# A change to a kernel

A Trainium2 kernel in raw Bass. Each change is traced through the code before it is run; then its result is given, and at the end why.

## The inputs

From the reference program:

~~~python
D_MODEL = 1024
BATCH = 1
SEQ = 1024
DEPTH = 2
GLA_HEADS = 4
GLA_DK = 64
GLA_DV = 128
GLA_GATE_RANK = 16
GLA_TAU = 16.0
GLA_CHUNK = 64
MLA_HEADS = 4
MLA_NOPE = 128
MLA_ROPE = 64
MLA_V = 128
MLA_Q_RANK = 256
MLA_KV_RANK = 128
ROPE_THETA = 10000.0
ATTN_BLOCK = 128
D_GLA = GLA_HEADS * GLA_DV
D_MLA = MLA_HEADS * MLA_V
D_MIX = D_GLA + D_MLA
D_FF = 4 * D_MODEL
N_MOD = 6
RMS_EPS = 1e-6
IN_SIZES = (GLA_HEADS * GLA_DK, GLA_HEADS * GLA_DK, D_GLA, D_GLA, GLA_GATE_RANK,
            MLA_Q_RANK, MLA_KV_RANK, MLA_ROPE)
D_IN = sum(IN_SIZES)
DEPTH_2 = 1
CHUNK = 64
EPS = 1e-6
D_MIX_2 = D_MODEL
HEAD_DIM = 64
A_WIDTH = 3 * D_MIX_2 // 8
A_HEADS = A_WIDTH // HEAD_DIM
A_BLOCK = 128
B_WIDTH = 3 * D_MIX_2 // 8
B_HEADS = B_WIDTH // HEAD_DIM
CONV_WIDTH = 4
LRU_C = 8.0
C_WIDTH = D_MIX_2 - A_WIDTH - B_WIDTH
C_GROUP_DIM = 16
C_GROUPS = C_WIDTH // C_GROUP_DIM
C_STATE = 64
OFF_A_U = 0
OFF_A_V = OFF_A_U + A_WIDTH
OFF_B_X = OFF_A_V + A_WIDTH
N_GROUPS = 4
TOP_K = 2
def setup_inputs(seed=0):
    out = dict(first_inputs(seed))
    for name, value in second_inputs(seed + 1).items():
        if name != "x":
            out[name + "_2"] = value
    return out
def setup_inputs(seed=0):
    import zlib
    import numpy as np
    out = dict(_drawn_inputs(seed))
    spreads = {}
    factors = {'gla_out_norm': 5.075,
     'q_a_norm': 8.0,
     'kv_a_norm': 7.131,
     'q_norm_nope': 8.0,
     'k_norm_nope': 8.0,
     'q_norm_rope': 8.0,
     'k_norm_rope': 8.0,
     'norm_mix_g_2': 4.18,
     'a_v_norm_g_2': 8.0,
     'a_spatial_b_2': 8.0,
     'b_conv_b_2': 4.822,
     'b_rg_b_2': 8.0,
     'b_ig_b_2': 8.0,
     'c_a_re_2': 8.0,
     'c_glu_b_2': 8.0,
     'mix_out_norm_g_2': 5.119,
     'norm_ffn_g_2': 4.619,
     'router_group_b_2': 7.712,
     'router_expert_b_2': 23.343,
     'final_norm_g_2': 8.302}
    for name, (base, spread) in spreads.items():
        noise = np.random.default_rng([zlib.crc32(name.encode()), seed]).standard_normal(out[name].shape)
        drawn = base * np.exp(spread * noise) if base else spread * noise
        out[name] = jnp.asarray(drawn.astype(out[name].dtype))
    for name, factor in factors.items():
        out[name] = (out[name] * factor).astype(out[name].dtype)
    return out
~~~

## The kernel

This version passes the check below. Parts that the changes do not touch are left out, as marked.

~~~python
import numpy as np
import concourse.bass as bass
from concourse import mybir
ALU = mybir.AluOpType
ACT = mybir.ActivationFunctionType
AX = mybir.AxisListType
F32 = mybir.dt.float32
F32R = mybir.dt.float32r
I32 = mybir.dt.int32
P = 128
S, D, DEPTH = 1024, 1024, 2
NT, KC = S // P, D // P
GH, DK, DV, GR = 4, 64, 128, 16
MH, NOPE, ROPE, MV, QR, KVR = 4, 128, 64, 128, 256, 128
HALF_ROPE = ROPE // 2
D_FF = 4 * D
FFC = D_FF // 256
# ... lines 18 to 30 left out
CW, CGD = 256, 16
# ... lines 32 to 43 left out
K_ID, K_ONE = 0, P
# ... lines 45 to 77 left out
    def up(self, *key, by=1):
        self.n += by
        self.k.values[(self.name, *key)] = self.n
        return self.sem, by
    def dma(self, *key):
        return self.up(*key, by=16)
    def at(self, *key):
        if self.k.known:
            return self.sem, self.k.known[(self.name, *key)]
        return self.sem, 1
# ... lines 88 to 97 left out
    def up(self):
        return self.steps.up(self.steps.n)
# ... lines 100 to 102 left out
    def wait_ge(self, *counts):
        for sem, value in counts:
            if self.seen.get(sem.name, 0) < value:
                self.seen[sem.name] = value
                self.api.wait_ge(sem, value)
class Area:
    def __init__(self, arena, at=0):
        self.arena, self.at = arena, at
    def skip(self, n):
        self.at += n
    def take(self, *shape):
        n = int(np.prod(shape))
        view = self.arena[:, self.at:self.at + n]
        self.at += n
        assert self.at <= ARENA, self.at
        return shaped(view, shape)
class Views:
    pass
def shaped(view, shape):
    names = " ".join(f"d{i}" for i in range(len(shape)))
    if len(shape) > 1:
        view = view.rearrange(f"p ({names}) -> p {names}", **{f"d{i}": w for i, w in enumerate(shape) if i})
    return view
def spread(ap, *shape):
    return ap.broadcast_to(list(shape))
def at(i, n=P):
    return slice(i * n, (i + 1) * n)
def flat(ap):
    return ap.rearrange("p a n -> p (a n)")
class Kit:
    def __init__(self, nc, dram, known):
        self.nc, self.d, self.known, self.values = nc, dram, known, {}
        self.S = Signals(self)
# ... lines 136 to 140 left out
        self.ps = [self.psum[:, b, :] for b in range(8)]
        self.weights = self.memory("weight_ring", 4 * 2048)[:].rearrange("p (a b) -> p a b", b=2048)
        self.const = nc.alloc_sbuf_tensor("const", [P, K_END], F32)
        self.arena = self.memory("arena", ARENA)
# ... lines 145 to 147 left out
        self.cond = nc.alloc_sbuf_tensor("cond", [P, KC], F32)
        self.cos = nc.alloc_sbuf_tensor("cos", [P, NT, HALF_ROPE], F32)
        self.sin = nc.alloc_sbuf_tensor("sin", [P, NT, HALF_ROPE], F32)
        self.mod = nc.alloc_sbuf_tensor("mod", [P, DEPTH, 2, 2, KC], F32)
        self.gate = nc.alloc_sbuf_tensor("gate", [P, 2, D], F32)
        self.small = nc.alloc_sbuf_tensor("small", [P, 1024], F32)
    def memory(self, name, words):
        self.starts[name] = -(-self.nc.sbuf_base // 32) * 32
        return self.nc.alloc_sbuf_tensor(name, [P, words], F32)
    def rounded(self, view):
        name, words = view.tensor.name, int(np.prod(view.shape[1:]))
        key = (name, view.offset, words)
        if key not in self.twins:
            self.twins[key] = self.nc.alloc_sbuf_tensor_at(f"{name}_r{len(self.twins)}", [P, words], F32R,
                                                           offset=self.starts[name] + 4 * view.offset)
        return bass.AP(self.twins[key], 0, ((words, P), *view.ap[1:]))
    def c(self, at, n=P):
        return self.const[:, at:at + n]
# ... lines 166 to 169 left out
    def mm(self, out, pairs, start=True, stop=True):
        for n, (lhs, rhs) in enumerate(pairs):
            i = self.nc.tensor.matmul(out, lhs, rhs, start=start and n == 0, stop=stop and n == len(pairs) - 1)
        return i
    def split_mm(self, out, quads, start=True, stop=True):
        return self.mm(out, [p for lh, ll, rh, rl in quads for p in ((lh, rh), (lh, rl), (ll, rh))], start, stop)
# ... lines 176 to 202 left out
def pool_rsqrt(k, out, total, width):
    G = k.pool
    k.nc.gpsimd.tensor_scalar(out, total, 1.0 / width, EPS, ALU.mult, ALU.add).then_inc(*G.up())
    G.wait_ge(G.last)
    return k.nc.gpsimd.tensor_tensor(out, out, k.minus_half(out.shape[1]), ALU.pow)
def sp_setup(k):
    nc, d, S_ = k.nc, k.d, k.S
# ... lines 210 to 212 left out
    V = k.setup = Views()
    n = NT * HALF_ROPE
    A = Area(k.arena, 30720)
    V.pos, V.angle = A.take(NT), A.take(n)
    V.tmp = [[A.take(n), A.take(n)] for _ in range(2)]
def dve_condition(k):
    nc, S_, D_ = k.nc, k.S, k.dve
# ... lines 220 to 225 left out
    v.tensor_tensor(k.cond[:], k.cond[:], f, ALU.mult).then_inc(*S_.setup_dve.up("cond"))
    D_.wait_ge(S_.setup_dve.at("cond"))
def dve_angles(k):
    nc, S_, D_, V = k.nc, k.S, k.dve, k.setup
# ... lines 230 to 239 left out
    nc, S_, A_, V = k.nc, k.S, k.act, k.setup
# ... lines 241 to 246 left out
PIECE = 512
def ada_part(i):
    return i // 6, i % 6 // 2, i % 2
class AdaPlace:
    def __init__(self, k, name, slots, at_, pieces):
        self.name, self.slots, self.pieces = name, slots, pieces
        A = Area(k.arena, at_)
        self.acc, self.bias = [A.take(PIECE) for _ in range(2)], [A.take(PIECE) for _ in range(2)]
    def w(self, n):
        return shaped(self.slots[n % len(self.slots)], (4, PIECE))
def ada_views(k):
    words = lambda at_: k.arena[:, at_:at_ + 2048]
    ring = [k.weights[:, n, :] for n in range(4)]
    k.ada = {0: AdaPlace(k, "first", [words(2048 * n) for n in range(4)] + ring, 26624, (0, 1, 2, 3))}
    spots = [words(n) for n in (16640, 18688, 32768, 34816)]
# ... lines 262 to 268 stand in the diff
def ada_bias_arrived(k, n):
    return k.S.ada_bias0 if n % 2 == 0 else k.S.ada_bias1
def sp_ada_half(k, place, l, n):
    nc, S_, E, d = k.nc, k.S, k.sp, k.d
    i, half, slots = place.pieces[n // 2], n % 2, len(place.slots)
    if n >= slots:
        E.wait_ge(S_.ada_dve.at("half", l, place.pieces[(n - slots) // 2], n % 2))
    cols = at(i, PIECE)
    w = d["w_ada"][l].rearrange("(k p) n -> p k n", p=P)
    if half == 0:
        if n >= 4:
            E.wait_ge(S_.ada_dve.at("half", l, place.pieces[n // 2 - 2], 0))
# ... lines 281 to 288 left out
def dve_ada_half(k, place, l, n):
    S_, E = k.S, k.dve
    i, half, b = place.pieces[n // 2], n % 2, n // 2 % 2
    acc, w = place.acc[b], place.w(n)
# ... lines 293 to 297 left out
    for c in range(4):
# ... lines 299 to 303 left out
        ins = k.nc.vector.scalar_tensor_tensor(acc, w[:, c, :], k.cond[:, 4 * half + c:4 * half + c + 1], before, ALU.mult, ALU.add)
        ins.then_inc(*(E.up() if c < 3 else S_.ada_dve.up("half", l, i, half)))
def pe_ada_sum(k, place, l, m):
    S_, E = k.S, k.pe
    i = place.pieces[m]
    acc, what = place.acc[m % 2], ada_part(i)[1]
# ... lines 310 to 312 left out
    if what == 2:
        ins = k.mm(k.ps[7], [(k.c(K_ONE), acc)])
    else:
        for j in range(4):
            ins = k.mm(k.ps[7][:, j:j + 1], [(acc[:, at(j)], k.c(K_ONE, 1))])
    ins.then_inc(*S_.ada_pe.up("sum", l, i))
def dve_ada_take(k, place, l, m):
    S_, E, v = k.S, k.dve, k.nc.vector
    i = place.pieces[m]
    part, what, n = ada_part(i)
    E.wait_ge(S_.ada_pe.at("sum", l, i))
    if what == 2:
        ins = v.tensor_copy(k.gate[:, part, at(n, PIECE)], k.ps[7])
    else:
# ... lines 327 to 332 stand in the diff
    nc.sync.dma_start(V.bias[0:1], d["b_ada"][l][at(u)].rearrange("(o n) -> o n", o=1)).then_inc(*S_.unit_in.dma())
    nc.sync.dma_start(V.w, d["w_ada"][l].rearrange("(k p) n -> p k n", p=P)[:, :, at(u)]).then_inc(*S_.unit_in.dma(l, u))
# ... lines 335 to 366 stand in the diff
        sp_ada_half(k, k.ada[0], 0, n)
# ... lines 368 to 379 left out
    V = k.mix = Views()
    ring = Area(k.weights.rearrange("p a b -> p (a b)"))
    V.kT, V.val = ring.take(MH, S), ring.take(NT, MH * MV)
    A = Area(k.arena, 8192)
    V.w_qk, V.w_am, V.w_v, V.w_o = A.take(KC, 512), A.take(KC, GR + 448), A.take(KC, 512), A.take(KC, 512)
    V.rt = A.take(2, MH + 1, HALF_ROPE)
    A = Area(k.arena, 0)
    V.decay, V.ql, V.kl = A.take(LEVELS, 2, P), A.take(LEVELS, 2, P), A.take(LEVELS, 2, P)
    V.attn, V.qh, V.kn = A.take(GH, P), A.take(MH * (NOPE + ROPE)), A.take(MH * NOPE)
    V.pe_in, V.pe_rot, V.eb = A.take(MH + 1, ROPE), A.take(MH + 1, ROPE), A.take(2, P)
    A = Area(k.arena, 24576)
    V.xt, V.xn = A.take(D), A.take(D)
    V.go, V.vt, V.o, V.o_sq = (A.take(GH * DV) for _ in range(4))
    V.hT, V.wkv_up = A.take(KC, P), A.take(MH * (NOPE + MV))
    V.qk, V.ga, V.z, V.la, V.b = A.take(4, P), A.take(P), A.take(2, P), A.take(2, P), A.take(2, P)
    V.ebl, V.m_q = A.take(2, P), A.take(QR + KVR)
    V.wq_up, V.w_gate, V.qe = A.take(2, MH * (NOPE + ROPE)), A.take(GH * DK), A.take(2, P)
    V.kd, V.kdn, V.state, V.mT, V.q_out = A.take(2, P), A.take(2, P), A.take(2, 2 * DV), A.take(3, P), A.take(MH, P)
    A = Area(k.arena, 36864)
    V.kpeT, V.qpe_out = A.take(S), A.take(MH, P)
    k.kT, k.kpeT, k.val = V.kT, V.kpeT, V.val
    V.tmp = k.scratch[:, 0:MH * (NOPE + ROPE)]
    g = k.small
    V.qa_g, V.kva_g, V.qn_g, V.kn_g, V.bg, V.out_g = g[:, 0:2], g[:, 2:3], g[:, 3:4], g[:, 4:5], g[:, 5:7], g[:, 8:8 + DV]
    V.pe_g = g[:, 256:256 + (MH + 1) * ROPE].rearrange("p (h r) -> p h r", r=ROPE)
    V.q3, V.t3, V.kn3, V.o3, V.go3 = (x.rearrange("p (h n) -> p h n", h=MH) for x in (V.qh, V.tmp, V.kn, V.o, V.go))
    V.attn4 = V.attn.rearrange("p (a g) n -> p a g n", a=2)
# ... lines 407 to 409 left out
    S_ = k.S
# ... lines 411 to 417 left out
    S_ = k.S
# ... lines 419 to 421 left out
def sp_gains(k, l):
    nc, S_, V, d = k.nc, k.S, k.mix, k.d
# ... lines 424 to 426 left out
    s.dma_start(V.out_g, d["gla_out_norm"][l].partition_broadcast(P)).then_inc(*S_.gains_in.dma())
    for h in range(MH + 1):
        gain = d["q_norm_rope" if h < MH else "k_norm_rope"][l]
        s.dma_start(V.pe_g[:, h, :], gain.partition_broadcast(P)).then_inc(*S_.gains_in.dma(l))
def sp_mixer_weights(k, l):
    nc, S_, E, V, d = k.nc, k.S, k.sp, k.mix, k.d
    wi = d["w_in"][l].rearrange("(k p) n -> p k n", p=P)
    if l > 0:
        E.wait_ge(S_.ff_pe.at("up", l - 1, FFC - 1, 3))
    nc.sync.dma_start(V.w_am, wi[:, :, C_A:]).then_inc(*S_.w_am_in.dma(l))
    nc.sync.dma_start(V.w_qk, wi[:, :, 0:512]).then_inc(*S_.w_qk_in.dma(l))
    nc.sync.dma_start(V.wq_up, d["w_q_up"][l].rearrange("(k p) n -> p k n", p=P)).then_inc(*S_.up_in.dma())
    nc.sync.dma_start(V.w_gate[0:GR], d["w_gate_up"][l]).then_inc(*S_.up_in.dma())
    nc.sync.dma_start(V.w_o, wi[:, :, C_O:C_O + 512]).then_inc(*S_.w_o_in.dma(l))
    nc.sync.dma_start(V.w_v, wi[:, :, C_V:C_V + 512]).then_inc(*S_.w_v_in.dma(l))
    if l > 0:
        E.wait_ge(S_.ff_pe.at("down", l - 1, FFC - 2, NT - 1, 1))
    nc.sync.dma_start(V.wkv_up, d["w_kv_up"][l]).then_inc(*S_.up_in.dma(l))
def sp_first_x(k, l):
    nc, S_, E, V = k.nc, k.S, k.sp, k.mix
    if l > 0:
        E.wait_ge(x_stored(k, 0).at(l - 1))
    nc.sync.dma_start(V.xt, x_of(k, l)[at(0), :]).then_inc(*S_.x_in.dma(l, 0))
def sp_next_x(k, l, t):
    nc, S_, E, V = k.nc, k.S, k.sp, k.mix
# ... lines 452 to 455 left out
def sp_mixer(k, l):
    nc, S_, E, V, d = k.nc, k.S, k.sp, k.mix, k.d
    sp_next_x(k, l, 1)
    for t in range(NT):
        if t + 2 < NT:
            sp_next_x(k, l, t + 2)
        E.wait_ge(S_.mix_act.at("q", l, t), S_.mix_act.at("qpe", l, t))
# ... lines 463 to 466 left out
def pool_mixer(k, l):
    nc, S_, E, V, st = k.nc, k.S, k.pool, k.mix, k.stat
    gp, out = nc.gpsimd, S_.mix_pool
    E.wait_ge(S_.mix_act.at("sq_x", l, 0))
    pool_rsqrt(k, st[:, 1:2], st[:, 0:1], D).then_inc(*out.up("x", l, 0))
    before_mixer(k, E, l)
    gp.memset(V.state, 0.0).then_inc(*out.up("zero", l))
    for t in range(NT):
# ... lines 475 to 487 stand in the diff
        pool_rsqrt(k, st[:, 24:28], st[:, 24:28], DV).then_inc(*out.up("o", l, t))
def pe_turn_x(k, l, t):
    S_, E, V = k.S, k.pe, k.mix
    E.wait_ge(S_.mix_dve.at("xn", l, t))
    for half in range(2):
        if t > 0:
            E.wait_ge(S_.mix_act.at("qk", l, t - 1), S_.mix_dve.at("z", l, t - 1))
        if t > 1:
            E.wait_ge(S_.mix_act.at("kpe", l, t - 2), S_.mix_act.at("kd", l, t - 2))
        k.turn4(k.ps[1 + half], V.xn, half).then_inc(*S_.mix_pe.up("turn_x", l, t, half))
def pe_ga(k, l, t):
    S_, E, V = k.S, k.pe, k.mix
    E.wait_ge(S_.mix_dve.at("h0", l, t), S_.mix_act.at("h1", l, t))
    if t == 0:
        E.wait_ge(S_.w_am_in.at(l))
    else:
        E.wait_ge(S_.mix_act.at("q_up", l, t - 1, 1))
    k.mm(k.ps[0][0:GR, 0:P], [(V.w_am[:, c, 0:GR], V.hT[:, c, :]) for c in range(KC)]).then_inc(*S_.mix_pe.up("ga", l, t))
def pe_qk(k, l, t):
    S_, E, V = k.S, k.pe, k.mix
    if t == 0:
        E.wait_ge(S_.w_qk_in.at(l))
    else:
        E.wait_ge(S_.mix_act.at("kv", l, t - 1, 0))
    for j in range(4):
        i = k.mm(k.ps[1][:, at(j)], [(V.w_qk[:, c, at(j)], V.hT[:, c, :]) for c in range(KC)])
    i.then_inc(*S_.mix_pe.up("qk", l, t))
def pe_z(k, l, t):
    S_, E, V = k.S, k.pe, k.mix
    E.wait_ge(S_.mix_act.at("ga", l, t))
    if t == 0:
        E.wait_ge(S_.up_in.at(l), S_.mix_act.at("h1", l, 0))
    else:
        E.wait_ge(S_.mix_act.at("kv", l, t - 1, 1), S_.mix_dve.at("level", l, t - 1, 1))
# ... lines 522 to 534 stand in the diff
    if lv == 0:
        E.wait_ge(read.at("ql", l, t), made.at("mT", l, t), made.at("q_up", l, t, 0))
    elif lv == 1:
        E.wait_ge(made.at("kv", l, t, 1), made.at("v", l, t))
    elif lv == 2:
# ... lines 540 to 551 left out
def pe_mixer(k, l):
    S_, E, V, ps = k.S, k.pe, k.mix, k.ps
    out, made, read = S_.mix_pe, S_.mix_act, S_.mix_dve
    if l > 0:
        E.wait_ge(S_.ff_dve.at("down", l - 1, FFC - 1, NT - 1, 1))
    pe_turn_x(k, l, 0)
    pe_ga(k, l, 0)
# ... lines 559 to 564 stand in the diff
            E.wait_ge(read.at("state", l, t - 1))
        k.mm(ps[4][:, 0:448], [(V.hT[:, c, :], V.w_am[:, c, GR:GR + 448]) for c in range(KC)]).then_inc(*out.up("m", l, t))
        if more:
            pe_turn_x(k, l, t + 1)
        if t == 0:
# ... lines 570 to 580 stand in the diff
                E.wait_ge(made.at("kT", l, t - 1) if n == 0 else made.at("qpe", l, t - 1))
            elif n == 1:
                E.wait_ge(made.at("ga", l, 0))
            cols = slice(n * 384, (n + 1) * 384)
            k.mm(ps[bank][:, 0:384], [(V.mT[:, c, :], V.wq_up[:, c, cols]) for c in range(2)]).then_inc(*out.up("q_up", l, t, n))
        if more:
            E.wait_ge(read.at("h0", l, t + 1), made.at("h1", l, t + 1))
        else:
            E.wait_ge(made.at("qk", l, t), made.at("kpe", l, t - 1), made.at("kd", l, t - 1), read.at("z", l, t))
        for n, bank in enumerate((1, 2)):
            k.mm(ps[bank], [(V.mT[:, 2, :], V.wkv_up[:, at(n, 512)])]).then_inc(*out.up("kv_up", l, t, n))
        if more:
            pe_ga(k, l, t + 1)
        E.wait_ge(read.at("m_q", l, t), made.at("m_read", l, t), read.at("silu", l, t), made.at("qk", l, t))
        sc = pair(k, 4)
        for g in range(2):
            for a in range(2):
                r = slice(64 * a, 64 * a + 64)
                i = k.mm(sc[:, a, at(g)], [(V.qk[r, 2 + g, :], V.qk[r, g, :])])
# ... lines 600 to 607 left out
        E.wait_ge(read.at("rot", l, t), made.at("ga", l, t + 1) if more else made.at("q_up", l, t, 1))
        k.turn([(ps[0][0:ROPE, at(h)], V.pe_rot[:, h, :]) for h in range(MH)]).then_inc(*out.up("turn_qpe", l, t))
        E.wait_ge(made.at("qk", l, t + 1) if more else made.at("kv", l, t, 0))
        k.turn([(ps[1][0:ROPE, 0:P], V.pe_rot[:, MH, :])]).then_inc(*out.up("turn_kpe", l, t))
# ... lines 612 to 614 left out
        E.wait_ge(read.at("qn", l, t), read.at("level", l, t, 3))
        k.turn([(ps[6][:, at(h)], V.q3[:, h, 0:NOPE]) for h in range(MH)]).then_inc(*out.up("turn_q", l, t))
# ... lines 617 to 622 stand in the diff
        else:
            E.wait_ge(read.at("state", l, t - 1))
        for g in range(2):
            i = k.mm(ps[3][:, at(g, 256)], [(V.qe[:, g, :], V.state[:, g, :])], stop=False)
            if g == 1:
                i.then_inc(*out.up("state_read", l, t))
            for h in (2 * g, 2 * g + 1):
                i = k.mm(ps[3][:, at(h)], [(V.attn[:, 2 * (h % 2) + g, :], V.vt[:, at(h)])], start=False, stop=h % 2 == 1)
        i.then_inc(*out.up("o", l, t))
        E.wait_ge(made.at("kd", l, t), read.at("level", l, t, 5))
        for g in range(2):
# ... lines 634 to 640 stand in the diff
    if t > 0:
        E.wait_ge(S_.mix_pe.at("turn_x", l, t - 1, 1), S_.mix_dve.at("xn", l, t - 1))
    k.nc.scalar.activation(V.xn, V.xt, ACT.Square, accum_out=k.stat[:, 0:1]).then_inc(*S_.mix_act.up("sq_x", l, t))
def modulated(k, l):
    return k.S.ada_dve.at("take", 0, 3) if l == 0 else k.S.ada_dve.at("unit_take", l, 15)
def act_turned_x(k, l, t):
    S_, E, V = k.S, k.act, k.mix
    E.wait_ge(modulated(k, l))
    E.wait_ge(S_.mix_pe.at("turn_x", l, t, 1))
    if t > 0:
        E.wait_ge(S_.mix_pe.at("v", l, t - 1))
# ... lines 652 to 656 left out
    S_, E, V = k.S, k.act, k.mix
# ... lines 658 to 662 left out
    S_, E, V = k.S, k.act, k.mix
# ... lines 664 to 669 left out
def act_mixer(k, l):
    nc, S_, E, V, d, st = k.nc, k.S, k.act, k.mix, k.d, k.stat
# ... lines 672 to 678 left out
    for t in range(NT):
        more = t + 1 < NT
        if more:
# ... lines 682 to 684 left out
        E.wait_ge(out.at("abs", l, t))
# ... lines 686 to 691 stand in the diff
        s.activation(V.ebl, V.ebl, ACT.Exp).then_inc(*out.up("ebl", l, t))
        E.wait_ge(pe.at("go", l, t))
# ... lines 694 to 711 stand in the diff
            E.wait_ge(pe.at("q_up", l, t, n))
            if t > 0:
                E.wait_ge(pe.at("turn_q", l, t - 1))
            s.activation(V.qh[:, n * 384:(n + 1) * 384], k.ps[bank][:, 0:384], ACT.Copy).then_inc(*out.up("q_up", l, t, n))
        E.wait_ge(out.at("q_up", l, t, 1))
        s.activation(V.tmp, V.qh, ACT.Square).then_inc(*out.up("q_sq", l, t))
        for n, bank in enumerate((1, 2)):
            E.wait_ge(pe.at("kv_up", l, t, n))
            kv = k.ps[bank].rearrange("p (h n) -> p h n", h=2)
            s.activation(V.val[:, t, n * 256:(n + 1) * 256].rearrange("p (h n) -> p h n", n=MV), kv[:, :, NOPE:], ACT.Copy).then_inc(*E.up())
            if t > 0:
                E.wait_ge(pe.at("turn_k", l, t - 1))
            s.activation(V.kn[:, n * 256:(n + 1) * 256].rearrange("p (h n) -> p h n", h=2), kv[:, :, 0:NOPE], ACT.Copy).then_inc(*out.up("kv", l, t, n))
# ... lines 725 to 745 left out
    S_, E, V = k.S, k.dve, k.mix
# ... lines 747 to 749 left out
    S_, E, V = k.S, k.dve, k.mix
# ... lines 751 to 758 left out
    S_, E, V = k.S, k.dve, k.mix
# ... lines 760 to 764 left out
def dve_mixer(k, l):
    nc, S_, E, V, st = k.nc, k.S, k.dve, k.mix, k.stat
# ... lines 767 to 771 left out
    for t in range(NT):
# ... lines 773 to 786 left out
        for g in range(2):
            v.tensor_tensor_scan(V.b[:, g, :], k.c(K_ONE), V.la[:, g, :], 0.0, ALU.mult, ALU.add).then_inc(*E.up())
        E.wait_ge(E.last)
        for lv in range(LEVELS):
# ... lines 791 to 794 left out
            v.tensor_tensor(dd[:, :, 1, :], bb[:, :, 1, :], mid, ALU.subtract)
            v.tensor_tensor(dd[:, :, 0, :], mid, bb[:, :, 0, :], ALU.subtract)
# ... lines 797 to 802 stand in the diff
        wide = lambda ap, n: spread(ap.unsqueeze(1), P, n, 2, P)
        v.tensor_tensor(V.kl[:, 0:LATE], wide(V.qk[:, 2:4, :], LATE), V.decay[:, 0:LATE], ALU.mult)
        v.tensor_tensor(V.ql, wide(V.qk[:, 0:2, :], LEVELS), V.decay, ALU.mult).then_inc(*out.up("ql", l, t))
# ... lines 806 to 814 stand in the diff
        v.tensor_scalar_add(V.go, V.go, 1.0).then_inc(*E.up())
        E.wait_ge(E.last)
        v.reciprocal(V.go, V.go).then_inc(*E.up())
        E.wait_ge(E.last)
        v.tensor_tensor(V.go, V.go, k.ps[5], ALU.mult).then_inc(*out.up("silu", l, t))
# ... lines 820 to 823 left out
        v.tensor_reduce(st[:, 16:20], V.tmp[:, 0:512].rearrange("p (h n) -> p h n", h=MH), AX.X, ALU.add).then_inc(*E.up())
# ... lines 825 to 856 left out
        v.tensor_tensor(V.pe_rot[:, :, hi], V.pe_rot[:, :, hi], V.rt[:, 1], ALU.add).then_inc(*out.up("rot", l, t))
# ... lines 858 to 877 left out
    V = k.att = Views()
    A = Area(k.arena, 8192)
    V.qT, V.qpeT = [A.take(S) for _ in range(2)], [A.take(S) for _ in range(2)]
    V.prob = [A.take(S) for _ in range(2)]
    V.probT = [A.take(NT, P) for _ in range(2)]
    V.out = [A.take(MV) for _ in range(2)]
    V.scale = float((NOPE + ROPE) ** -0.5)
# ... lines 885 to 893 left out
    S_ = k.S
# ... lines 895 to 899 left out
    nc, V, d = k.nc, k.att, k.d
    nc.sync.dma_start(V.qT[h % 2], d["q_all"][h]).then_inc(*queries_arrived(k, h).dma())
    nc.sync.dma_start(V.qpeT[h % 2][0:ROPE], d["qpe_all"][h]).then_inc(*queries_arrived(k, h).dma(l, h))
def sp_attention(k, l):
    nc, S_, E, V, d = k.nc, k.S, k.sp, k.att, k.d
# ... lines 905 to 911 left out
    for n in range(ATT):
        h, qt, _ = att_step(n)
# ... lines 914 to 926 left out
    S_, E, V = k.S, k.pe, k.att
# ... lines 928 to 938 left out
def pe_prob_turn(k, l, n):
    S_, E, V = k.S, k.pe, k.att
    _, qt, _ = att_step(n)
# ... lines 942 to 950 left out
def pe_att_out(k, l, n):
    S_, E, V = k.S, k.pe, k.att
    h, qt, _ = att_step(n)
# ... lines 954 to 975 left out
def dve_att_max(k, l, n):
    S_, E, V = k.S, k.dve, k.att
    v = k.nc.vector
    _, _, w = att_step(n)
    sc = pair(k, 2 * (n % 2)).rearrange("p a b -> p (a b)")
    mx, _ = att_stat(k, n)
# ... lines 982 to 989 left out
def dve_attention(k, l):
    S_, E, V = k.S, k.dve, k.att
# ... lines 992 to 994 left out
    for n in range(ATT):
        _, qt, _ = att_step(n)
        if n + 1 < ATT:
            dve_att_max(k, l, n + 1)
        _, sm = att_stat(k, n)
# ... lines 1000 to 1011 left out
def act_att_exp(k, l, n):
    S_, E, V = k.S, k.act, k.att
    _, _, w = att_step(n)
# ... lines 1015 to 1022 left out
def act_att_out(k, l, n):
    S_, E, V = k.S, k.act, k.att
    _, sm = att_stat(k, n)
# ... lines 1026 to 1029 left out
def act_attention(k, l):
    S_, E, V = k.S, k.act, k.att
    before_attention(k, E, l)
    act_att_exp(k, l, 0)
    for n in range(ATT):
        _, qt, _ = att_step(n)
# ... lines 1036 to 1046 left out
    A, V = Area(k.arena), Views()
    k.outs = V
    V.x, V.hT, hi = A.take(NT, D), A.take(KC, S), A.take(KC, S)
    V.h_hi, V.h_lo = k.rounded(hi), k.rounded(V.hT)
    V.w = A.take(KC, D)
    A.skip(KC * 256)
    V.xn, V.tmp, V.mixed = A.take(D), A.take(D), A.take(D)
    V.mT = shaped(k.weights[:, 3, 0:KC * P], (KC, P))
def before_output(k, E, l):
    S_ = k.S
# ... lines 1057 to 1059 left out
    nc, S_, E, V, d = k.nc, k.S, k.sp, k.outs, k.d
# ... lines 1061 to 1068 left out
    S_, E, V = k.S, k.pe, k.outs
# ... lines 1070 to 1075 left out
    S_, E, V = k.S, k.pe, k.outs
# ... lines 1077 to 1083 left out
    S_, E, V = k.S, k.pe, k.outs
# ... lines 1085 to 1105 left out
    S_, E, V = k.S, k.act, k.outs
# ... lines 1107 to 1112 left out
    S_, E, V = k.S, k.act, k.outs
# ... lines 1114 to 1118 left out
    S_, E, V = k.S, k.act, k.outs
# ... lines 1120 to 1127 left out
    nc, S_, E, V, d = k.nc, k.S, k.act, k.outs, k.d
# ... lines 1129 to 1142 left out
def dve_residual(k, l, t):
    S_, E, V = k.S, k.dve, k.outs
    v = k.nc.vector
    for half in range(2):
        cols = at(half, 512)
# ... lines 1148 to 1152 left out
    S_, E, V = k.S, k.dve, k.outs
# ... lines 1154 to 1159 left out
    S_, E, V = k.S, k.dve, k.outs
# ... lines 1161 to 1166 left out
    S_, E, V = k.S, k.dve, k.outs
# ... lines 1168 to 1184 left out
def pool_output(k, l):
    S_, E, st = k.S, k.pool, k.stat
    for t in range(NT):
# ... lines 1188 to 1190 left out
        pool_rsqrt(k, st[:, 1:2], st[:, 0:1], D).then_inc(*S_.out_pool.up("x", l, t))
        if t == 4:
            pool_up_low(k, l, 0)
def ff_views(k):
    A, V = Area(k.arena), Views()
    k.ff = V
    V.x = A.take(NT, D)
    V.h_lo, V.h_hi = k.rounded(A.take(KC, S)), k.rounded(A.take(KC, S))
# ... lines 1199 to 1205 stand in the diff
def up_slot(n):
    return (2 * n - 1 if n else 0) % 4
def down_slot(n):
    return (2 * n + 2 if n < FFC - 1 else 2 * n + 1) % 4
def up_part(n, j):
    return (j % 2, j // 2) if n == 0 else (j // 2, j % 2)
def up_last(n, blk):
    return 2 + blk if n == 0 else 1 + 2 * blk
# ... lines 1214 to 1223 left out
def ff_bank(k, u):
    return k.ps[u % 7]
def ff_bank_read(k, l, u):
    up, n, j = ff_use(u - 7)
    return k.S.ff_act.at("relu", l, n, j) if up else k.S.ff_dve.at("down", l, n, j // 2, j % 2)
def before_ff(k, E, l):
    S_ = k.S
# ... lines 1231 to 1243 left out
def unit_range(n):
    return range(3 * n, min(3 * n + 3, len(UNITS)))
def sp_ff(k, l):
    S_, E = k.S, k.sp
# ... lines 1248 to 1250 left out
    for n in range(2, FFC + 1):
# ... lines 1252 to 1260 left out
        else:
            E.wait_ge(S_.ff_pe.at("down", l, m - 2, NT - 1, 1))
# ... lines 1263 to 1266 left out
    if l + 1 < DEPTH:
# ... lines 1268 to 1270 left out
    for t in range(NT):
        E.wait_ge(S_.ff_dve.at("down", l, FFC - 1, t, 1))
        k.nc.sync.dma_start(k.d["x_res"][at(t), :], k.ff.x[:, t, :]).then_inc(*x_stored(k, t).dma(l))
        if t == 1 and l + 1 < DEPTH:
# ... lines 1275 to 1299 stand in the diff
            b = n % 2
            for j in range(4):
                blk, half = up_part(n, j)
                cols = at(half, 512)
                whole, hi = V.u[b][:, blk, cols], V.u_hi[b][:, blk, cols]
                E.wait_ge(pe.at("up", l, n, j))
                if n >= 2:
                    E.wait_ge(pe.at("down", l, n - 2, NT - 1, 1))
                s.activation(whole, ff_bank(k, up_use(n) + j), ACT.Relu).then_inc(*out.up("relu", l, n, j))
                E.wait_ge(out.at("relu", l, n, j))
# ... lines 1310 to 1315 stand in the diff
    for blk in range(2):
        E.wait_ge(S_.ff_act.at("up_hi", l, n, blk))
        here = (slice(None), slice(None), at(blk))
        k.nc.gpsimd.tensor_tensor(V.up_lo[up_slot(n)][here], w[here], V.up_hi[here].bitcast(F32), ALU.subtract).then_inc(*S_.ff_pool.up("up_lo", l, n, blk))
def pool_ff(k, l):
    if l + 1 < DEPTH:
        before_ff(k, k.pool, l)
        k.nc.gpsimd.memset(k.ada_unit.bias, 0.0).then_inc(*k.S.ada_pool.up("unit_zero", l + 1))
    for n in range(1, FFC):
        pool_up_low(k, l, n)
def dve_down_weights(k, l, n):
    S_, E, V = k.S, k.dve, k.ff
    v, w = k.nc.vector, V.down_w[down_slot(n)]
# ... lines 1329 to 1335 stand in the diff
    before_ff(k, E, l)
    dve_down_weights(k, l, 0)
    for n in range(FFC + 1):
        if n > 1:
            dve_down_weights(k, l, n - 1)
        if n < FFC:
            b = n % 2
            for j in range(4):
                blk, half = up_part(n, j)
                cols = at(half, 512)
                E.wait_ge(S_.ff_act.at("u_hi", l, n, j))
                v.tensor_tensor(V.u_lo[b][:, blk, cols], V.u[b][:, blk, cols], V.u_hi[b][:, blk, cols].bitcast(F32), ALU.subtract).then_inc(*out.up("u_lo", l, n, j))
        if n > 0:
            m = n - 1
            for j in range(16):
                t, half = j // 2, j % 2
                xs = V.x[:, t, at(half, 512)]
                E.wait_ge(pe.at("down", l, m, t, half))
# ... lines 1354 to 1364 stand in the diff
    blk, half = up_part(n, j)
    cols, wc, u = at(half, 512), at(blk), up_use(n) + j
    E.wait_ge(S_.ff_act.at("up_hi", l, n, blk), S_.ff_pool.at("up_lo", l, n, blk))
# ... lines 1368 to 1374 left out
    i = k.split_mm(ff_bank(k, u), [(V.up_hi[:, c, wc], V.up_lo[slot][:, c, wc], V.h_hi[:, c, cols], V.h_lo[:, c, cols]) for c in range(KC)])
    i.then_inc(*S_.ff_pe.up("up", l, n, j))
def pe_up(k, l, n):
    for j in range(4):
        if n > 0 or j > 1:
# ... lines 1380 to 1393 stand in the diff
                pe_ada_unit(k, l + 1, unit)
def pe_ff(k, l):
# ... lines 1396 to 1398 left out
    for n in range(1, FFC):
# ... lines 1400 to 1403 left out
    A = Area(k.arena)
    k.yT, k.hT2 = A.take(KC, S), A.take(KC, S)
    V = k.gat = Views()
    V.w_a, V.ws, V.vg, V.rows = A.take(KC, 2 * AW), A.take(AH, P), A.take(AW), A.take(P)
    V.xn, V.wsT = [A.take(D) for _ in range(2)], A.take(AH, P)
    V.u, V.vv, V.junk, V.ya = [A.take(AW) for _ in range(2)], A.take(AW), A.take(AW), A.take(AW)
    V.x = k.ff.x
    k.cols = k.small
    r = lambda name, n: k.d[name][0].rearrange("(k p) -> k p", p=P)
    d = k.d
    V.pieces = [(r("norm_mix_g_2", 8), 8, 0), (r("mix_out_norm_g_2", 8), 8, 8), (d["a_spatial_b_2"][0], AH, 16),
                (r("b_conv_b_2", 3), 3, 24), (r("b_rg_b_2", 3), 3, 27), (r("b_ig_b_2", 3), 3, 30), (r("b_lambda_2", 3), 3, 33),
                (d["b_conv_w_2"][0].rearrange("w (k p) -> (w k) p", p=P), 12, 36), (r("c_d_2", 2), 2, 48), (r("c_glu_b_2", 2), 2, 50)]
# ... lines 1417 to 1853 left out
def dve_ssm_start(k):
# ... lines 1855 to 1857 left out
    pw, rot = V.power, V.rot
# ... lines 1859 to 1881 left out
    for n in (1, 2, 4):
# ... lines 1883 to 1885 left out
        tmp = tuple(flat(V.tmp[:, r])[:, 0:8 * n].rearrange("p (n q) -> p n q", q=8) for r in range(2))
# ... lines 1887 to 1919 left out
    tmp = tuple(flat(V.tmp[:, r]).rearrange("p (n q c) -> p n q c", q=8, c=CGD) for r in range(2))
# ... lines 1921 to 1950 left out
    for lv in range(7):
# ... lines 1952 to 1954 left out
        part = tuple(V.tmp[:, r, :, 0:n] for r in range(2))
# ... lines 1956 to 2747 left out
~~~

## The check

Each version is built for the chip and then run in the instruction-level simulator with its race detector on. The run must end, and the outputs must be finite and agree with the reference within bounds. A version can fail by a data race, a semaphore race, a deadlock, NaN or inf, wrong values, a read of memory that it has not written, or a refusal by the build. The simulator fills memory that was never written with NaN and refuses most reads of bytes that still belong to an earlier tile.

## Change 1, to the kernel above

~~~diff
--- before.py
+++ after.py
@@ -262,7 +262,7 @@
     k.ada_att = [AdaPlace(k, "late", spots, 20736, pieces) for pieces in ((4, 5, 6, 7, 8, 9, 10, 11), (10, 11))]
     A = Area(k.arena, 36864)
     V = k.ada_unit = Views()
-    V.w, V.acc, V.bias = A.take(KC, P), A.take(P), A.take(P)
+    V.w, V.acc, V.bias = A.take(KC, P), [A.take(P) for _ in range(2)], A.take(P)
 def ada_arrived(k, n):
     S_ = k.S
     return (S_.ada_in0, S_.ada_in1, S_.ada_in2, S_.ada_in3, S_.ada_in4, S_.ada_in5, S_.ada_in6, S_.ada_in7)[n]
@@ -327,6 +327,8 @@
         ins = v.tensor_scalar_add(k.mod[:, l, part, what, 4 * n:4 * n + 4], k.ps[7][:, 0:4], float(what))
     ins.then_inc(*S_.ada_dve.up("take", l, i))
 UNITS = tuple(range(40))
+def unit_column(u):
+    return P * (u % 3)
 def sp_ada_unit(k, l, u):
     nc, S_, E, V, d = k.nc, k.S, k.sp, k.ada_unit, k.d
     E.wait_ge(S_.ada_dve.at("unit", l, u - 1) if u > 0 else S_.ada_pool.at("unit_zero", l))
@@ -335,32 +337,35 @@
 def dve_ada_unit(k, l, u):
     S_, E, V = k.S, k.dve, k.ada_unit
     E.wait_ge(S_.unit_in.at(l, u))
-    if u > 0:
-        E.wait_ge(S_.ada_pe.at("unit", l, u - 1))
+    acc = V.acc[u % 2]
+    if u > 1:
+        E.wait_ge(S_.ada_pe.at("unit", l, u - 2))
     for c in range(KC):
         if c > 0:
             E.wait_ge(E.last)
-        ins = k.nc.vector.scalar_tensor_tensor(V.acc, V.w[:, c, :], k.cond[:, c:c + 1], V.acc if c else V.bias, ALU.mult, ALU.add)
+        ins = k.nc.vector.scalar_tensor_tensor(acc, V.w[:, c, :], k.cond[:, c:c + 1], acc if c else V.bias, ALU.mult, ALU.add)
         ins.then_inc(*(E.up() if c < KC - 1 else S_.ada_dve.up("unit", l, u)))
 def pe_ada_unit(k, l, u):
     S_, E, V = k.S, k.pe, k.ada_unit
+    acc, first = V.acc[u % 2], unit_column(u)
     E.wait_ge(S_.ada_dve.at("unit", l, u))
-    if u > 0:
-        E.wait_ge(S_.ada_dve.at("unit_take", l, u - 1))
+    if u >= 3:
+        E.wait_ge(S_.ada_dve.at("unit_take", l, 3 * (u // 3) - 1))
     if ada_part(u // 4)[1] == 2:
-        ins = k.mm(k.ps[7][:, 0:P], [(k.c(K_ONE), V.acc)])
+        ins = k.mm(k.ps[7][:, first:first + P], [(k.c(K_ONE), acc)])
     else:
-        ins = k.mm(k.ps[7][:, 0:1], [(V.acc, k.c(K_ONE, 1))])
+        ins = k.mm(k.ps[7][:, first:first + 1], [(acc, k.c(K_ONE, 1))])
     ins.then_inc(*S_.ada_pe.up("unit", l, u))
 def dve_ada_unit_take(k, l, u):
     S_, E, v = k.S, k.dve, k.nc.vector
     part, what, n = ada_part(u // 4)
-    E.wait_ge(S_.ada_pe.at("unit", l, u))
+    first = unit_column(u)
+    E.wait_ge(S_.ada_pe.at("unit", l, min(3 * (u // 3) + 2, UNITS[-1])))
     if what == 2:
-        ins = v.tensor_copy(k.gate[:, part, at(4 * n + u % 4)], k.ps[7][:, 0:P])
+        ins = v.tensor_copy(k.gate[:, part, at(4 * n + u % 4)], k.ps[7][:, first:first + P])
     else:
         c = 4 * n + u % 4
-        ins = v.tensor_scalar_add(k.mod[:, l, part, what, c:c + 1], k.ps[7][:, 0:1], float(what))
+        ins = v.tensor_scalar_add(k.mod[:, l, part, what, c:c + 1], k.ps[7][:, first:first + 1], float(what))
     ins.then_inc(*S_.ada_dve.up("unit_take", l, u))
 def sp_first_modulation(k):
     for n in range(8):
@@ -475,13 +480,13 @@
         if t + 1 < NT:
             E.wait_ge(S_.mix_act.at("sq_x", l, t + 1))
             pool_rsqrt(k, st[:, 1:2], st[:, 0:1], D).then_inc(*out.up("x", l, t + 1))
+        E.wait_ge(S_.mix_act.at("m_read", l, t))
+        pool_rsqrt(k, st[:, 4:5], st[:, 4:5], QR).then_inc(*E.up())
+        pool_rsqrt(k, st[:, 5:6], st[:, 5:6], KVR).then_inc(*out.up("m", l, t))
         E.wait_ge(S_.mix_act.at("decay", l, t), S_.mix_act.at("qk", l, t))
         if t > 0:
             E.wait_ge(S_.mix_pe.at("level", l, t - 1, LEVELS - 1))
         gp.tensor_tensor(V.kl[:, LATE:], spread(V.qk[:, 2:4, :].unsqueeze(1), P, 2, 2, P), V.decay[:, LATE:], ALU.mult).then_inc(*out.up("kl", l, t))
-        E.wait_ge(S_.mix_act.at("m_read", l, t))
-        pool_rsqrt(k, st[:, 4:5], st[:, 4:5], QR).then_inc(*E.up())
-        pool_rsqrt(k, st[:, 5:6], st[:, 5:6], KVR).then_inc(*out.up("m", l, t))
         E.wait_ge(S_.mix_dve.at("means", l, t))
         gp.tensor_tensor(st[:, 8:21], st[:, 8:21], k.minus_half(13), ALU.pow).then_inc(*out.up("heads", l, t))
         E.wait_ge(S_.mix_dve.at("o_sum", l, t))
@@ -522,13 +527,17 @@
     for g in range(2):
         i = k.mm(k.ps[2][:, at(2 + g)], [(V.w_gate[0:GR, at(g)], V.ga[0:GR])])
     i.then_inc(*S_.mix_pe.up("z", l, t))
+GATE_FIRST = 2
 def pe_go(k, l, t):
     S_, E, V = k.S, k.pe, k.mix
     if t == 0:
         E.wait_ge(S_.w_o_in.at(l))
     else:
         E.wait_ge(S_.mix_dve.at("level", l, t - 1, 5))
-    k.mm(k.ps[5], [(V.hT[:, c, :], V.w_o[:, c, :]) for c in range(KC)]).then_inc(*S_.mix_pe.up("go", l, t))
+    k.mm(k.ps[5], [(V.hT[:, c, :], V.w_o[:, c, :]) for c in range(GATE_FIRST)], stop=False)
+def pe_go_rest(k, l, t):
+    V = k.mix
+    k.mm(k.ps[5], [(V.hT[:, c, :], V.w_o[:, c, :]) for c in range(GATE_FIRST, KC)], start=False).then_inc(*k.S.mix_pe.up("go", l, t))
 def pe_level(k, l, t, lv):
     S_, E, V = k.S, k.pe, k.mix
     out, made, read = S_.mix_pe, S_.mix_act, S_.mix_dve
@@ -559,6 +568,7 @@
     pe_qk(k, l, 0)
     pe_z(k, l, 0)
     pe_go(k, l, 0)
+    pe_go_rest(k, l, 0)
     for t in range(NT):
         more = t + 1 < NT
         if t > 0:
@@ -570,11 +580,13 @@
             E.wait_ge(S_.w_v_in.at(l))
         else:
             E.wait_ge(read.at("o_read", l, t - 1))
-        k.mm(ps[3], [(V.hT[:, c, :], V.w_v[:, c, :]) for c in range(KC)]).then_inc(*out.up("v", l, t))
+        value = [(V.hT[:, c, :], V.w_v[:, c, :]) for c in range(KC)]
+        k.mm(ps[3], value[:6], stop=False)
         E.wait_ge(read.at("m_q", l, t))
         if t > 0:
             E.wait_ge(made.at("q", l, t - 1))
         k.turn([(ps[6][:, at(j)], V.m_q[:, at(j)]) for j in range(3)]).then_inc(*out.up("mT", l, t))
+        k.mm(ps[3], value[6:], start=False).then_inc(*out.up("v", l, t))
         E.wait_ge(made.at("mT", l, t))
         for n, bank in enumerate((7, 0)):
             if t > 0:
@@ -617,6 +629,8 @@
         E.wait_ge(read.at("kn", l, t))
         k.turn([(ps[7][:, at(h)], V.kn3[:, h, :]) for h in range(MH)]).then_inc(*out.up("turn_k", l, t))
         pe_level(k, l, t, 6)
+        if more:
+            pe_go(k, l, t + 1)
         E.wait_ge(read.at("level", l, t, 6), read.at("qe", l, t))
         if t == 0:
             E.wait_ge(S_.mix_pool.at("zero", l))
@@ -634,7 +648,7 @@
             i = k.mm(ps[4][:, at(g, 256)], [(V.kdn[:, g, :], V.vt[:, at(g, 256)])])
         i.then_inc(*out.up("s", l, t))
         if more:
-            pe_go(k, l, t + 1)
+            pe_go_rest(k, l, t + 1)
 def act_norm_x(k, l, t):
     S_, E, V = k.S, k.act, k.mix
     E.wait_ge(S_.x_in.at(l, t))
@@ -686,6 +700,12 @@
         s.activation(V.la, V.la, ACT.Exp, scale=-1.0).then_inc(*E.up())
         E.wait_ge(E.last)
         s.activation(V.la, V.la, ACT.Ln, bias=1.0).then_inc(*out.up("ln", l, t))
+        E.wait_ge(pe.at("m", l, t))
+        s.activation(V.tmp[:, 0:QR], k.ps[4][:, 0:QR], ACT.Square, accum_out=st[:, 4:5]).then_inc(*E.up())
+        s.activation(V.tmp[:, QR:QR + KVR], k.ps[4][:, QR:QR + KVR], ACT.Square, accum_out=st[:, 5:6]).then_inc(*E.up())
+        if t > 0:
+            E.wait_ge(dve.at("rot", l, t - 1))
+        s.activation(V.pe_in[:, MH, :], k.ps[4][:, QR + KVR:448], ACT.Copy).then_inc(*out.up("m_read", l, t))
         E.wait_ge(dve.at("ebl", l, t))
         s.activation(V.decay, V.decay, ACT.Exp).then_inc(*out.up("decay", l, t))
         s.activation(V.eb, V.b, ACT.Exp).then_inc(*out.up("eb", l, t))
@@ -694,18 +714,12 @@
         if t > 0:
             E.wait_ge(dve.at("o", l, t - 1))
         s.activation(V.go, k.ps[5], ACT.Exp, scale=-1.0).then_inc(*out.up("go", l, t))
-        E.wait_ge(pe.at("m", l, t))
-        s.activation(V.tmp[:, 0:QR], k.ps[4][:, 0:QR], ACT.Square, accum_out=st[:, 4:5]).then_inc(*E.up())
-        s.activation(V.tmp[:, QR:QR + KVR], k.ps[4][:, QR:QR + KVR], ACT.Square, accum_out=st[:, 5:6]).then_inc(*E.up())
-        if t > 0:
-            E.wait_ge(dve.at("rot", l, t - 1))
-        s.activation(V.pe_in[:, MH, :], k.ps[4][:, QR + KVR:448], ACT.Copy).then_inc(*out.up("m_read", l, t))
-        E.wait_ge(pe.at("v", l, t))
-        s.activation(V.vt, k.ps[3], ACT.Copy).then_inc(*out.up("v", l, t))
         E.wait_ge(pe.at("mT", l, t))
         for j in range(3):
             i = s.activation(V.mT[:, j, :], k.ps[6][:, at(j)], ACT.Copy, scale=V.qa_g[:, j:j + 1] if j < 2 else V.kva_g)
         i.then_inc(*out.up("mT", l, t))
+        E.wait_ge(pe.at("v", l, t))
+        s.activation(V.vt, k.ps[3], ACT.Copy).then_inc(*out.up("v", l, t))
         if more:
             act_turned_x(k, l, t + 1)
         for n, bank in enumerate((7, 0)):
@@ -797,6 +811,9 @@
         for g in range(2):
             i = v.tensor_scalar(V.ebl[:, g, :], V.b[:, g, :], V.b[:, g, P - 1:P], -1.0, ALU.subtract, ALU.mult)
         i.then_inc(*out.up("ebl", l, t))
+        E.wait_ge(act.at("m_read", l, t), pool.at("m", l, t))
+        v.tensor_scalar(V.m_q[:, 0:QR], k.ps[4][:, 0:QR], st[:, 4:5], None, ALU.mult)
+        v.tensor_scalar(V.m_q[:, QR:QR + KVR], k.ps[4][:, QR:QR + KVR], st[:, 5:6], None, ALU.mult).then_inc(*out.up("m_q", l, t))
         E.wait_ge(act.at("decay", l, t), act.at("qk", l, t))
         if t > 0:
             E.wait_ge(pe.at("level", l, t - 1, LEVELS - 1))
@@ -806,9 +823,6 @@
         E.wait_ge(act.at("ebl", l, t))
         v.tensor_tensor(V.kd, V.qk[:, 2:4, :], V.ebl, ALU.mult).then_inc(*out.up("kd", l, t))
         v.tensor_tensor(V.qe, V.qk[:, 0:2, :], V.eb, ALU.mult).then_inc(*out.up("qe", l, t))
-        E.wait_ge(act.at("m_read", l, t), pool.at("m", l, t))
-        v.tensor_scalar(V.m_q[:, 0:QR], k.ps[4][:, 0:QR], st[:, 4:5], None, ALU.mult)
-        v.tensor_scalar(V.m_q[:, QR:QR + KVR], k.ps[4][:, QR:QR + KVR], st[:, 5:6], None, ALU.mult).then_inc(*out.up("m_q", l, t))
         if t + 1 < NT:
             dve_turned_x(k, l, t + 1)
         E.wait_ge(act.at("go", l, t))
@@ -1199,7 +1213,8 @@
     V.u = [A.take(2, S) for _ in range(2)]
     V.u_hi = [k.rounded(A.take(2, S)) for _ in range(2)]
     V.u_lo = [k.rounded(b) for b in V.u]
-    V.up_hi, V.down_hi = k.rounded(A.take(KC, 256)), k.rounded(A.take(2, D))
+    up, down = A.take(KC * 256), A.take(2 * D)
+    V.up_hi, V.down_hi = k.rounded(shaped(up, (KC, 256))), [k.rounded(shaped(w, (2, D))) for w in (down, up)]
     V.up_w = [shaped(k.weights[:, n, :], (KC, 256)) for n in range(4)]
     V.down_w = [shaped(k.weights[:, n, :], (2, D)) for n in range(4)]
     V.up_lo, V.down_lo = [k.rounded(w) for w in V.up_w], [k.rounded(w) for w in V.down_w]
@@ -1275,25 +1290,30 @@
             sp_first_x(k, l + 1)
 def act_up_high(k, l, n):
     S_, E, V = k.S, k.act, k.ff
+    for blk in range(2):
+        act_up_block(k, l, n, blk)
+def act_up_block(k, l, n, blk):
+    S_, E, V = k.S, k.act, k.ff
     E.wait_ge(ff_arrived(k, up_slot(n)).at("up", l, n))
-    for blk in range(2):
-        if n > 0:
-            E.wait_ge(S_.ff_pe.at("up", l, n - 1, up_last(n - 1, blk)))
-        k.nc.scalar.activation(V.up_hi[:, :, at(blk)], V.up_w[up_slot(n)][:, :, at(blk)], ACT.Copy).then_inc(*S_.ff_act.up("up_hi", l, n, blk))
+    if n > 0:
+        E.wait_ge(S_.ff_pe.at("up", l, n - 1, up_last(n - 1, blk)))
+    k.nc.scalar.activation(V.up_hi[:, :, at(blk)], V.up_w[up_slot(n)][:, :, at(blk)], ACT.Copy).then_inc(*S_.ff_act.up("up_hi", l, n, blk))
+def down_high(k, n):
+    return k.ff.down_hi[1 if n == FFC - 1 else 0]
 def act_down_high(k, l, n):
     S_, E, V = k.S, k.act, k.ff
     E.wait_ge(S_.ff_dve.at("gated", l, n))
-    if n > 0:
+    if n == FFC - 1:
+        E.wait_ge(S_.ff_pe.at("up", l, n, 3))
+    elif n > 0:
         E.wait_ge(S_.ff_pe.at("down", l, n - 1, NT - 1, 1))
-    k.nc.scalar.activation(V.down_hi, V.down_w[down_slot(n)], ACT.Copy).then_inc(*S_.ff_act.up("down_hi", l, n))
+    k.nc.scalar.activation(down_high(k, n), V.down_w[down_slot(n)], ACT.Copy).then_inc(*S_.ff_act.up("down_hi", l, n))
 def act_ff(k, l):
     nc, S_, E, V, d = k.nc, k.S, k.act, k.ff, k.d
     s, out, pe = nc.scalar, S_.ff_act, S_.ff_pe
     before_ff(k, E, l)
     act_down_high(k, l, 0)
     for n in range(FFC + 1):
-        if 0 < n < FFC:
-            act_up_high(k, l, n)
         if n > 1:
             act_down_high(k, l, n - 1)
         if n < FFC:
@@ -1310,6 +1330,9 @@
                 s.activation(whole, whole, ACT.Square).then_inc(*E.up())
                 E.wait_ge(E.last)
                 s.activation(hi, whole, ACT.Copy).then_inc(*out.up("u_hi", l, n, j))
+                for blk in range(2):
+                    if n + 1 < FFC and j == up_last(n, blk):
+                        act_up_block(k, l, n + 1, blk)
 def pool_up_low(k, l, n):
     S_, E, V = k.S, k.pool, k.ff
     w = V.up_w[up_slot(n)]
@@ -1329,7 +1352,7 @@
     E.wait_ge(ff_arrived(k, down_slot(n)).at("down", l, n))
     v.tensor_tensor(w, w, spread(k.gate[:, 1:2, :], P, 2, D), ALU.mult).then_inc(*S_.ff_dve.up("gated", l, n))
     E.wait_ge(S_.ff_act.at("down_hi", l, n))
-    v.tensor_tensor(V.down_lo[down_slot(n)], w, V.down_hi.bitcast(F32), ALU.subtract).then_inc(*S_.ff_dve.up("down_lo", l, n))
+    v.tensor_tensor(V.down_lo[down_slot(n)], w, down_high(k, n).bitcast(F32), ALU.subtract).then_inc(*S_.ff_dve.up("down_lo", l, n))
 def dve_ff(k, l):
     S_, E, V = k.S, k.dve, k.ff
     v, out, pe = k.nc.vector, S_.ff_dve, S_.ff_pe
@@ -1354,11 +1377,12 @@
                 if m > 0:
                     E.wait_ge(out.at("down", l, m - 1, t, half))
                 v.tensor_tensor(xs, xs, ff_bank(k, down_use(m) + j), ALU.add).then_inc(*out.up("down", l, m, t, half))
+                if j == 0 and m > 0 and l + 1 < DEPTH:
+                    for u in unit_range(m - 1):
+                        dve_ada_unit_take(k, l + 1, u)
                 for i, u in enumerate(unit_range(m) if l + 1 < DEPTH else ()):
                     if j == 1 + 5 * i:
                         dve_ada_unit(k, l + 1, u)
-                    if j == min(9 + 5 * i, 15):
-                        dve_ada_unit_take(k, l + 1, u)
 def pe_up_part(k, l, n, j):
     S_, E, V = k.S, k.pe, k.ff
     slot = up_slot(n)
@@ -1380,14 +1404,14 @@
             pe_up_part(k, l, n, j)
 def pe_down(k, l, n):
     S_, E, V = k.S, k.pe, k.ff
-    slot, b = down_slot(n), n % 2
+    slot, b, down_hi = down_slot(n), n % 2, down_high(k, n)
     E.wait_ge(S_.ff_act.at("down_hi", l, n), S_.ff_dve.at("down_lo", l, n), S_.ff_dve.at("u_lo", l, n, 3))
     for j in range(16):
         t, half, u = j // 2, j % 2, down_use(n) + j
         tok, cols = at(t), at(half, 512)
         if u >= 7:
             E.wait_ge(ff_bank_read(k, l, u))
-        i = k.split_mm(ff_bank(k, u), [(V.u_hi[b][:, c, tok], V.u_lo[b][:, c, tok], V.down_hi[:, c, cols], V.down_lo[slot][:, c, cols]) for c in range(2)])
+        i = k.split_mm(ff_bank(k, u), [(V.u_hi[b][:, c, tok], V.u_lo[b][:, c, tok], down_hi[:, c, cols], V.down_lo[slot][:, c, cols]) for c in range(2)])
         i.then_inc(*S_.ff_pe.up("down", l, n, t, half))
         for i, unit in enumerate(unit_range(n) if l + 1 < DEPTH else ()):
             if j == min(7 + 5 * i, 15):
~~~

### Trace

1. Hunks in order.
 - `ada_unit` gets two `acc` buffers. Its arena range starts at word 36864.
 - Units write one of three 128-column slices of `ps[7]`. `dve_ada_unit_take` waits for its whole group of three.
 - Pool computes "m" before "kl".
 - `pe_go` splits over `ps[5]` (2 + 6 chunks), and its first part moves after level 6.
 - The "v" product in `ps[3]` splits 6 + 2 around the "mT" turns in `ps[6]`.
 - ACT does "m_read" before "decay", and "mT" before "v". DVE does "m_q" before "ql".
 - In the FF, `down_hi` becomes a pair: the old region, and for n = 15 the words of `up_hi`.
 - `act_up_block` runs inside iteration n for n+1. Takes move to j = 0 of the next m. `pe_down` reads `down_high(k, n)`.

2. Unit space. 1024 + 2*128 + 128 = 1408 words, so 36864..38272. The mixer already takes 36864 + 1024 + 512 = 38400 under the same assert, so this fits. The FF ends where `ada_unit` begins: x 8192, h pairs to 24576, u to 28672, u_hi to 32768, `up` to 34816, `down` to 36864. No overlap there.

3. Could the unit handshake lock?
 - Group 0: DVE makes units 0, 1, 2 in m = 0 at j = 1, 6, 11. PE multiplies them in `pe_down(0)` at j = 7, 12, 15. `u > 1` makes DVE unit 2 wait for PE unit 0, which PE issues after j = 7 of the same down pass. Reaching that needs only seven free banks and DVE adds that come before j = 11.
 - m = 1, j = 0: takes of 0..2 wait for PE unit 2, which PE issued before `down(1)`. PE unit 3 waits for take 2, and DVE has passed it at j = 0.
 - Last: unit 39 alone in m = 13, and its take in m = 14 waits for `min(41, 39)` = 39. PE unit 39 waits for take 38 (m = 13, j = 0). All 40 are taken.

4. Bank 7. `ff_bank` is `u % 7`, so the FF never uses bank 7. Each unit matmul starts a group that clears written-bits for the bank but leaves data, as the Trainium skill's PSUM page says, and no unit accumulates. DVE reads only when the group's last PE increment has arrived, and the next group's first matmul waits for the last take. No PE/DVE overlap in the bank.

5. `acc` reuse: DVE unit u overwrites `acc[u % 2]` after PE unit u-2. `V.w` is reloaded after "unit" u-1. Both are closed by printed waits.

6. Split products. `ps[5]`: the first part has `start` on chunk 0 and `stop=False`, the rest has `start=False`. The matmuls between go to other printed banks (3, 4), and "go" is incremented only on the rest. The wait on "level" 5 travels with `pe_go`. `ps[3]`: the turns go to `ps[6]`, and ACT waits for "v" on the final part. Accumulation survives.

7. Order of m. ACT waits for `pe.at("m", l, t)` early. PE issues "m" at the top of t, after `read.at("state", l, t - 1)`, so it needs nothing from ACT's "decay" of t. Pool needs only "m_read", and DVE then needs Pool "m". No cycle appears. The ACT squares into `V.tmp` no longer follow the wait on `dve.at("o", l, t - 1)`. They still follow PE "m" of t, hence DVE "state" of t-1. Whether every DVE read of `V.tmp` in t-1 precedes "state" lies in left-out lines, so it stays open.
 `V.m_q` is rewritten after "m_read" of t, hence after PE "m" of t, which PE issues after the "mT" turns of t-1. That one closes.

8. `act_up_block`. `up_last(0, blk)` = 2, 3 and for n > 0 is 1, 3. ACT has already waited for `pe.at("up", l, n, j)` at that same j, so the reads of `up_hi` block blk are finished. Pool's earlier reads of that block precede the PE uses through "up_lo". Arrival of weights n+1 is needed one step sooner. Odd slots hold up weights (n = 2 in 3, n = 3 in 1), so the previous holder is up n-1, already consumed. The intervening SP waits are partly unprinted, but the one shown is `down m - 2`, which does not need this ACT step.

9. `down_hi` for n = 15. ACT waits for `ff_pe.at("up", l, 15, 3)` and then writes words 32768..34816. PE's `down(15)` reads them for all 16 products. Within the FF that is ordered: up 15 was the last user of `up_hi`, Pool's read comes before it through "up_lo", and PE waits for "down_hi" of 15.

10. Who else takes those words once up 15 ends? The mixer layout from 24576:
 - xt, xn to 26624; go, vt, o, o_sq to 28672; hT to 29696; wkv_up to 30720.
 - qk to 31232; ga to 31360; z to 31616; la to 31872; b to 32128; ebl to 32384; m_q to 32768.
 - wq_up takes 2*768 = 1536, so 32768..34304; w_gate takes 34304..34560.

 Both lie inside the new `down_hi[1]`.

11. What guards those loads? `sp_mixer_weights(k, 1)` has `E.wait_ge(S_.ff_pe.at("up", l - 1, FFC - 1, 3))`, and then starts DMAs into w_am, w_qk, `V.wq_up` and `V.w_gate[0:GR]`. That is the very event ACT waits for before writing `down_hi[1]`. The later wait, `down FFC-2`, stands only before `V.wkv_up`. In layer 0 the DMA can write 32768..34304 while ACT writes the rounded weights there and PE reads them through `down(15)`. No printed wait orders the DMA after `down(15)`.

12. Could the call's place close it? The call in SP's stream is not printed. If it came after the stores, which wait for every `ff_dve` "down" of 15, the DMA would be ordered. But then its own waits on up 15 and on down 14 would be pointless. They fit a prefetch issued under the last down pass, probably in the left-out `if l + 1 < DEPTH:` block ahead of the stores. `sp_first_x` is separately placed inside the store loop at t == 1. The old code was safe: `up_hi` was dead after up 15, and old `down_hi` sat at 34816..36864, clear of wq_up.

13. After layer 1 the gating views end near word 28544, so `down_hi[1]` meets nothing printed there.

14. Weighing. The units, split products and reordering look closed, apart from `V.tmp` resting partly on unseen lines. The strong finding is the overlap of `down_hi[1]` with wq_up and w_gate, both released by "up" 15 part 3. A race detector should report DMA writes against ACT writes or PE reads before any value comparison. The forecast is a data race in SBUF at the end of layer 0's FF.

Verdict before the run: it fails with a data race (chance of passing: 8 in 100).

### Result

The version failed with a data race.

~~~text
RaceCondition: Single-core race (core 0)
WRITE(arena_r6_55) without proper synchronization with prior op WRITE(arena) that updates up_in to 64, but this WRITE only waited on up_in >= 48. The prior op is SDMA packets on HWDGE queue of SP (qSPDynamicHW) engines 0,1,2,3,4,5,6,7,8,9,10,11,12,13,14,15 (#263 on engine 0).
Prior Instruction I-485 :  SP DMACopy out=[dt.float32@arena_set+32768:[[38400, 128], [768, 2], [1, 768]]] in=[dt.float32@in_w_q_up_set+196608:[[768, 128], [98304, 2], [1, 768]]] queue=qSPDynamicHW mode=Copy oob_is_err=True cce_op=AluOpType.bypass single_packet=False ant_dge_precooked=True  update:S[up_in]+=16
Current Instruction I-2235 : ACT Activation wait:S[ff_dve]>=335 out=[dt.float32r@arena_r6_55_set:[[2048, 128], [1, 2048]]] in=[dt.float32@weight_ring_set+6144:[[8192, 128], [1, 2048]], 0, 1, 0] func=ActivationFunctionType.Copy  update:S[ff_act]++1
~~~

## Trying a fix

Step 11 found this: `arena_r6_55` is `down_hi[1]`, written by ACT I-2235; the prior I-485 loads layer 1's `V.wq_up` at word 32768, raising `up_in` to 64. `V.w_gate` shares the slip. Both loads must follow layer 0's last `down(15)` product; the other prefetches stay early.

~~~diff
--- before.py
+++ after.py
@@ -441,11 +441,13 @@
     nc.sync.dma_start(V.w_am, wi[:, :, C_A:]).then_inc(*S_.w_am_in.dma(l))
     nc.sync.dma_start(V.w_qk, wi[:, :, 0:512]).then_inc(*S_.w_qk_in.dma(l))
-    nc.sync.dma_start(V.wq_up, d["w_q_up"][l].rearrange("(k p) n -> p k n", p=P)).then_inc(*S_.up_in.dma())
-    nc.sync.dma_start(V.w_gate[0:GR], d["w_gate_up"][l]).then_inc(*S_.up_in.dma())
     nc.sync.dma_start(V.w_o, wi[:, :, C_O:C_O + 512]).then_inc(*S_.w_o_in.dma(l))
     nc.sync.dma_start(V.w_v, wi[:, :, C_V:C_V + 512]).then_inc(*S_.w_v_in.dma(l))
     if l > 0:
         E.wait_ge(S_.ff_pe.at("down", l - 1, FFC - 2, NT - 1, 1))
-    nc.sync.dma_start(V.wkv_up, d["w_kv_up"][l]).then_inc(*S_.up_in.dma(l))
+    nc.sync.dma_start(V.wkv_up, d["w_kv_up"][l]).then_inc(*S_.up_in.dma())
+    if l > 0:
+        E.wait_ge(S_.ff_pe.at("down", l - 1, FFC - 1, NT - 1, 1))
+    nc.sync.dma_start(V.wq_up, d["w_q_up"][l].rearrange("(k p) n -> p k n", p=P)).then_inc(*S_.up_in.dma())
+    nc.sync.dma_start(V.w_gate[0:GR], d["w_gate_up"][l]).then_inc(*S_.up_in.dma(l))
 def sp_first_x(k, l):
     nc, S_, E, V = k.nc, k.S, k.sp, k.mix
~~~

PE's last `down(15)` product follows the ACT write and, through "down_lo", DVE's read, so both loads now follow every use of `down_hi[1]`. `up_in` still rises by 48 per layer, with its key on the last load. The risk is a lock if SP still owes `down(15)` something after this call; the old wait on `down(14)` makes that unlikely. A hidden fault in layer 1 or the left-out second part remains possible. Chance of passing: 82 in 100.

The patched version passed the check.

The pass confirms the cause and shows no lock; the patched version was not run on a chip. The race is cured, but more is ordered than needed: the message has I-485 ahead of ACT's write, so the call precedes the store loop, and SP's stores now wait for all of `down(15)`. So does `sp_first_x`, hence "the other prefetches stay early" does not hold for it; it holds for the five loads ahead of the new wait in `sp_mixer_weights`. The two moved loads no longer overlap the last down pass, which the shared words require.

## Why change 1 failed

The rule, which the code and message give: when words gain later uses, writes or reads, their reuse must be ordered behind the last of them. Before the change the "up" wait sufficed, since in the FF only `up_hi` held those words.

A chip is exposed too (not run): ACT can overwrite landed layer 1 weights, or the DMA can overwrite `down_hi[1]` under PE. The Trainium skill's DMA page says that the DMA engines do not wait on semaphores and that any wait happens on the issuing sequencer, so the load had to be held back by a wait of SP.

The trace in hindsight. The forecast before the run was right, and steps 9 to 11, which decided it, hold. Recounted, step 8 overstates one point: `up_slot(0)` is 0, so the slot of weights n+1 was last held by up n-1 only from n = 2 on; for weights 1 and 2 the earlier holder is not an up block of this pass. That does not touch the verdict. Step 12 guessed the unseen call's place; the message settles that the load was not ordered behind the last down pass, since it is the prior op to an ACT write of that pass. Step 7's doubt about `V.tmp` rests on left-out lines; the patched version leaves that ACT order unchanged and passes, which clears it for the simulator only. Step 8 also leaned on unprinted SP waits.

To carry over. When a buffer's words get a later second use, add up every other phase's layout over those words and check that every write into them for a later phase, a prefetch included, is ordered after the new last use, directly or through other waits.
